# A change to a kernel

A Trainium2 kernel in raw Bass. Each change is traced through the code before it is run; then its result is given, and at the end why.

## The inputs

From the reference program:

~~~python
D_MODEL = 1024
BATCH = 1
SEQ = 256
DEPTH = 4
DEC_BATCH = 8
DEC_SEQ = 16
PAST_LEN = 256
CHUNK = 64
N_MIXERS = 3
N_FOX = (DEPTH + 2) // 3
N_HGRN = (DEPTH + 1) // 3
N_POOL = DEPTH // 3
FOX_HEADS = 16
FOX_HEAD_DIM = D_MODEL // FOX_HEADS
Q_BLOCK = 128
HGRN_HEADS = 8
HGRN_DK = D_MODEL // HGRN_HEADS
HGRN_DV = D_MODEL // HGRN_HEADS
POOL_WINDOWS = (2, 4, 8, 16)
POOL_GROUP = D_MODEL // len(POOL_WINDOWS)
POOL_HIST = max(POOL_WINDOWS) - 1
FFN_HIDDEN = ((8 * D_MODEL + 3 * 256 - 1) // (3 * 256)) * 256
ALPHA = (2 * DEPTH) ** 0.25
BETA = (8 * DEPTH) ** -0.25
LN_EPS = 1e-5
RMS_EPS = 1e-6
kernel_name = 'hybrid_fox_hgrn2_pool_streaming_step'
_drawn_inputs = setup_inputs
def setup_inputs(seed: int = 0) -> dict:
    key = jax.random.key(seed)
    ks = jax.random.split(key, 20)
    nrm = lambda k, shape, s: s * jax.random.normal(k, shape, jnp.float32)
    return {
        'x_prompt': nrm(ks[0], (BATCH, SEQ, D_MODEL), 1.0),
        'x_sample': nrm(ks[1], (DEC_BATCH, DEC_SEQ, D_MODEL), 1.0),
        'cache_fox_k': nrm(ks[2], (N_FOX, DEC_BATCH, PAST_LEN, FOX_HEADS, FOX_HEAD_DIM), 1.0),
        'cache_fox_v': nrm(ks[3], (N_FOX, DEC_BATCH, PAST_LEN, FOX_HEADS, FOX_HEAD_DIM), 1.0),
        'cache_fox_lf': jax.nn.log_sigmoid(3.0 + jax.random.normal(ks[4], (N_FOX, DEC_BATCH, PAST_LEN, FOX_HEADS), jnp.float32)),
        'state_hgrn': nrm(ks[5], (N_HGRN, DEC_BATCH, HGRN_HEADS, HGRN_DK, HGRN_DV), 0.3),
        'cache_pool': nrm(ks[6], (N_POOL, DEC_BATCH, POOL_HIST, D_MODEL), 1.0),
        'w_fox_in': nrm(ks[7], (N_FOX, D_MODEL, 3 * D_MODEL + FOX_HEADS), D_MODEL ** -0.5),
        'b_fox_f': 1.0 + 5.0 * jax.random.uniform(ks[8], (N_FOX, FOX_HEADS), jnp.float32),
        'w_fox_out': nrm(ks[9], (N_FOX, D_MODEL, D_MODEL), BETA * D_MODEL ** -0.5),
        'w_hgrn_in': nrm(ks[10], (N_HGRN, D_MODEL, 4 * D_MODEL), D_MODEL ** -0.5),
        'hgrn_lb': nrm(ks[11], (DEPTH, HGRN_HEADS * HGRN_DK), 1.0),
        'hgrn_norm_g': 1.0 + nrm(ks[12], (N_HGRN, HGRN_DV), 0.1),
        'w_hgrn_out': nrm(ks[13], (N_HGRN, D_MODEL, D_MODEL), BETA * D_MODEL ** -0.5),
        'w_pool': nrm(ks[14], (N_POOL, len(POOL_WINDOWS), POOL_GROUP, POOL_GROUP), BETA * POOL_GROUP ** -0.5),
        'pool_scale': 1.0 + nrm(ks[15], (N_POOL, D_MODEL), 0.1),
        'w_ffn_in': nrm(ks[16], (DEPTH, D_MODEL, 2 * FFN_HIDDEN), D_MODEL ** -0.5),
        'w_ffn_out': nrm(ks[17], (DEPTH, FFN_HIDDEN, D_MODEL), BETA * FFN_HIDDEN ** -0.5),
        'ln_g': 1.0 + nrm(ks[18], (DEPTH, 2, D_MODEL), 0.1),
        'ln_b': nrm(ks[19], (DEPTH, 2, D_MODEL), 0.05),
    }
def setup_inputs(seed=0):
    import zlib
    import numpy as np
    out = dict(_drawn_inputs(seed))
    spreads = {}
    factors = {'cache_fox_lf': 4.432, 'state_hgrn': 4.258, 'hgrn_norm_g': 3.907}
    for name, (base, spread) in spreads.items():
        noise = np.random.default_rng([zlib.crc32(name.encode()), seed]).standard_normal(out[name].shape)
        drawn = base * np.exp(spread * noise) if base else spread * noise
        out[name] = __import__('jax').numpy.asarray(drawn.astype(out[name].dtype))
    for name, factor in factors.items():
        out[name] = (out[name] * factor).astype(out[name].dtype)
    return out
~~~

## The kernel

This version passes the check below. Parts that the changes do not touch are left out, as marked.

~~~python
from contextlib import ExitStack
import concourse.bass as bass
from concourse import mybir
F32 = mybir.dt.float32
F32R = mybir.dt.float32r
I32 = mybir.dt.int32
ALU = mybir.AluOpType
ACT = mybir.ActivationFunctionType
AX_X = mybir.AxisListType.X
D = 1024
P = 128
KD = D // P
SEQ, DB, DT, PAST = 256, 8, 16, 256
NTOK = 3
T = NTOK * P
DEPTH = 4
KINDS = ("fox", "hgrn", "pool")
HEADS, HD = 16, 64
# ... lines 19 to 23 left out
SCALE = HD ** -0.5
# ... lines 25 to 29 left out
WCOLS = 512
# ... lines 31 to 51 left out
def trunk_program(nc, x_prompt, x_sample, cache_fox_k, cache_fox_v, cache_fox_lf, state_hgrn, cache_pool,
# ... lines 53 to 56 left out
    ds = bass.ds
    START, UNITS = phase_starts()
    LN_LAST = 2 * DEPTH - 1
    with ExitStack() as ctx:
        place = {}
        def sb(name, shape, offset, dt=F32):
            size = 4
            for s in shape[1:]:
                size *= s
            size = -(-size // 32) * 32
            place[name] = offset + size
            return nc.alloc_sbuf_tensor_at(name, shape, dt, offset=offset)
        def after(name):
            return place[name]
        def sem(name):
            return ctx.enter_context(nc.semaphore(name))
        base = -(-nc.sbuf_base // 64) * 64
# ... lines 74 to 76 left out
        x_tok = sb("x_tok", [P, NTOK, D], after("w_lo"))
        gb = sb("gb", [P, 2, D], after("x_tok"))
        ident = sb("ident", [P, P], after("gb"))
# ... lines 80 to 86 stand in the diff
        lb_max = sb("lb_max", [P, KD], after("oml_col"))
        lb_sum = sb("lb_sum", [P, KD], after("lb_max"))
        stats = sb("stats", [P, NTOK, 2, 6], after("lb_sum"))
# ... lines 90 to 94 left out
        xT_hi = sb("xT_hi", [P, KD, T], after("t32"), F32R)
        xT_lo = sb("xT_lo", [P, KD, T], after("xT_hi"), F32R)
# ... lines 97 to 103 left out
        kT = sb("kT", [P, KD, T], u0)
        kv_tok = sb("kv_tok", [P, 2, NTOK, D], after("kT"))
# ... lines 106 to 126 stand in the diff
        rcp = sb("rcp", [P, 4, 2], after("rt"))
        k_c0 = sb("k_c0", [P, 2, D], after("rcp"))
        v_c0 = sb("v_c0", [P, 2, D], after("k_c0"))
        k_c1 = sb("k_c1", [P, 2, D], after("v_c0"))
# ... lines 131 to 136 stand in the diff
        p_p = sb("p_p", [P, 4, T], after("sel"))
        pT_p = sb("pT_p", [P, 2, T], after("p_p"))
# ... lines 139 to 177 left out
        ps = ctx.enter_context(nc.psum_tensor("ps", [P, 8, 512], F32))
# ... lines 179 to 184 left out
        const_set = sem("const_set")
        mask_loaded = sem("mask_loaded")
        ident_ready = sem("ident_ready")
# ... lines 188 to 195 left out
        def at(mark, value):
            return mark[0], value + mark[1]
# ... lines 198 to 200 left out
        TR = marks("tr", 2 * DEPTH, {"done": KD, "t32": KD, "hi": KD, "lo": KD},
                   [(k, n) for k in ("t32", "hi", "lo") for n in pooled])
        FFN = marks("ffn", DEPTH, {k: CF for k in ("silu", "h32", "hi", "lo")})
        fox_layers = [i for i in range(DEPTH) if KINDS[i % 3] == "fox"]
        FOX = dict(zip(fox_layers, marks("fox", len(fox_layers), {
            "wf_in": 16, "bf_in": 16, "lfc_in": 16, "wf_hi": 1, "wf_lo": 1, "ev_act": 3, "ev_dve": 3, "fproj": 1, "z": 1,
# ... lines 207 to 215 stand in the diff
            "k2", "k2T", "k2T_ev", "qb", "vm", "sc", "scm", "s1", "s1_ev", "sfin", "sfin_ev", "o", "ss", "rr", "out",
            "st0_in", "st1_in", "upd", "snew", "stored0", "stored1", "pstored0", "pstored1", "oT", "oT_32", "oT_hi", "oT_lo")}
            for i in range(DEPTH) if KINDS[i % 3] == "hgrn"}
        POOL = {i: {k: (sem(f"pool_{k}"), 0) for k in (
            "in", "consts", "hist_T", "hist_ev", "ext", "w", "z", "hi", "lo", "ysc", "stored")}
            for i in range(DEPTH) if KINDS[i % 3] == "pool"}
        y_stored = sem("y_stored")
# ... lines 223 to 228 stand in the diff
                if not iv(c) or m + CU * c >= RING:
                    sync.wait_ge(lo_ready, CU * c + (m - RING + 1))
                for kk in range(2):
                    dst, src = parts(kk)
                    sync.dma_start(dst, src).then_inc(raw_loaded[m % RING], 16)
            def square(w, m, c, u, cols):
                slot = m % RING
                rows = w.rearrange("(u kk p) n -> u kk p n", kk=2, p=P)
# ... lines 237 to 271 left out
        def _(act):
# ... lines 273 to 309 left out
            def fox(i, j):
# ... lines 311 to 315 left out
                nc.scalar.activation(qT[:, 0:4, :], ps[:, 0:4, 0:T], ACT.Copy).then_inc(f["ev_act"][0], 1)
                act.wait_ge(*at(f["wf_in"], 16))
                nc.scalar.activation(wf_hi[:, :, :], wf[:, :, :], ACT.Copy).then_inc(f["wf_hi"][0], 1)
                ahead(m0 + CU)
                with act.Fori(0, 2) as w:
                    for h in range(2):
                        for u in range(CU):
                            w_hi_of(m0 + (2 + h) * CU + RING + u, 2 * w)
                        if h == 0:
                            act.wait_ge(unit_used, 2 * CU * w + (m0 + 3 * CU))
                            nc.scalar.activation(kv_tok[:, ds(w, 1), :, 0:WCOLS],
                                                 ps[:, 0:3, :], ACT.Copy).then_inc(f["ev_act"][0], 1)
                for k in range(0, KD, 2):
                    act.wait_ge(*at(f["kT_done"], k + 1))
                    nc.scalar.activation(kT[:, k, :], ps[:, k, 0:T], ACT.Copy).then_inc(f["kT_a"][0], 1)
                act.wait_ge(*at(f["zma"], 2))
# ... lines 332 to 387 stand in the diff
                    ahead(m0 + CU * c)
                    act.wait_ge(unit_used, m0 + CU * (c + 1))
                    b0 = 4 * (c % 2)
                    h4 = slice(4 * (c % 2), 4 * (c % 2) + 4)
                    cols = slice(WCOLS * (c % 2), WCOLS * (c % 2) + WCOLS)
# ... lines 393 to 396 left out
                    elif c < 4:
                        nc.scalar.activation(sp[:, h4, :], ps[:, b0:b0 + 4, 0:T], ACT.Sigmoid)
                        nc.scalar.activation(sn[:, h4, :], ps[:, b0:b0 + 4, 0:T], ACT.Sigmoid,
                                             scale=-1.0).then_inc(f["ev"][0], 1)
                    elif c < 6:
                        nc.scalar.activation(vg[:, 0, :, cols], ps[:, b0:b0 + 3, :], ACT.Copy).then_inc(f["ev"][0], 1)
                    else:
                        nc.scalar.activation(vg[:, 1, :, cols], ps[:, b0:b0 + 3, :], ACT.Silu).then_inc(f["ev"][0], 1)
                act.wait_ge(*at(f["ev"], 8))
                def head(h2, s):
# ... lines 407 to 410 left out
                    nc.scalar.activation(b_h[:, :], sp[:, ds(h, 1), :], ACT.Ln, bias=lb_col[:, ds(h, 1)],
                                         scale=oml_col[:, ds(h, 1)]).then_inc(f["g"][0], 1)
# ... lines 413 to 423 left out
                    for t in range(NTOK):
                        nc.scalar.activation(sq[:, :], ps[:, 5, t * P:(t + 1) * P], ACT.Square,
                                             accum_out=ss[:, t:t + 1]).then_inc(f["ss"][0], 1)
# ... lines 427 to 474 left out
        def _(dve):
# ... lines 476 to 564 left out
            def fox(i, j):
# ... lines 566 to 596 left out
                ins.then_inc(f["heads8"][0], 1)
                dve.wait_ge(*at(f["lfT_done"], 1))
                V.tensor_scalar(cp[:, :], ps[0:HEADS, 0, 0:SEQ], -1.0 / SCALE, None, ALU.mult).then_inc(f["c_raw"][0], 1)
                V.tensor_scalar(craw[:, :, PAST:], ps[0:HEADS, 0, SEQ:T].rearrange("p (b t) -> p b t", b=DB),
                                -1.0 / SCALE, None, ALU.mult).then_inc(f["c_raw"][0], 1)
                V.tensor_scalar(craw[:, :, 0:PAST], ps[0:HEADS, 4:8, :].rearrange("p a (b t) -> p (a b) t", b=2),
                                -1.0 / SCALE, None, ALU.mult).then_inc(f["c_raw"][0], 1)
                dve.wait_ge(*at(f["c_raw"], 3))
                dve.wait_ge(*at(f["ones"], 1))
                V.tensor_tensor_scan(cp[:, :], ones[:, 0:SEQ], cp[:, :], 0.0, ALU.mult, ALU.add).then_inc(f["c"][0], 1)
                for b in range(DB):
                    V.tensor_tensor_scan(craw[:, b, :], ones[:, :], craw[:, b, :], 0.0, ALU.mult,
                                         ALU.add).then_inc(f["c"][0], 1)
                dve.wait_ge(*at(f["stored"], 16 * 6))
                def prompt_max(it, s):
                    dve.wait_ge(*at(f["scores"], 4 * it + (s + 1)))
                    V.tensor_reduce(mx[:, s, 0:1], ps[:, s, 0:P], AX_X, ALU.max)
                    V.tensor_reduce(mx[:, s, 1:2], ps[:, s, P:T], AX_X, ALU.max).then_inc(f["max"][0], 1)
# ... lines 615 to 685 stand in the diff
                f, m0 = HGR[i], START[i]["mix"]
                V.memset(cut[:, :], 1.0).then_inc(f["consts"][0], 1)
                V.memset(q_blk[:, :, :], 0.0)
                dve.wait_ge(*at(f["consts"], 1))
                V.memset(cut[:, 0:SEQ:P], 0.0)
                V.memset(cut[:, SEQ:T:DT], 0.0).then_inc(f["consts"][0], 1)
# ... lines 692 to 857 left out
        def _(pool):
            G = nc.gpsimd
            def lone_wait():
                pool.wait_ge(rowsT_done, 1)
# ... lines 862 to 864 left out
            def residual(n):
                ln = LN[n]
                pool.wait_ge(gb_loaded, 32 * (n + 1))
                for t in range(NTOK):
                    pool.wait_ge(*at(ln["xn"], t + 1))
                    G.tensor_tensor(x_tok[:, t, :], xn[:, t, :], gb[:, 0, :], ALU.mult).then_inc(ln["gx"][0], 1)
                    pool.wait_ge(*at(ln["gx"], t + 1))
                    G.tensor_tensor(x_tok[:, t, :], x_tok[:, t, :], gb[:, 1, :], ALU.add).then_inc(ln["x"][0], 1)
# ... lines 873 to 875 left out
            def fox(i, j):
                f, m0 = FOX[i], START[i]["mix"]
                if i:
                    pool.wait_ge(unit_used, m0)
# ... lines 880 to 892 stand in the diff
                    pool.dma_start(kp[j].rearrange("b (a p) h d -> p (b a) (h d)", p=P),
                                   kv_tok[:, n, 0:2, :]).then_inc(f["stored"][0], 16)
# ... lines 895 to 903 left out
                pool.dma_start(fox_lf_prompt[j].rearrange("b (a p) h -> p (b a) h", p=P), lf_tok[:, 0:2, :]).then_inc(
                    f["stored"][0], 16)
                pool.dma_start(fox_lf_sample[j].rearrange("b t h -> (b t) h"), lf_tok[:, 2, :]).then_inc(f["stored"][0], 16)
# ... lines 907 to 910 left out
                def stage_q(b, s):
                    cols = ds(DT * b + SEQ, DT)
                    G.tensor_copy(k_new[:, s, :, :], kT[:, :, cols])
                    for e in range(2):
                        ins = G.tensor_tensor(qbd[:, s, :, e, :], qT[:, :, cols],
                                              half[:, e:e + 1].unsqueeze(2).broadcast_to([P, KD, DT]), ALU.mult)
# ... lines 917 to 930 stand in the diff
                pool.dma_start(ng[:, :], hgrn_norm_g[j].partition_broadcast(P)).then_inc(f["ng_in"][0], 16)
                def load_state(h, s):
                    lone_wait()
                    pool.dma_start(S_b[:, s, :, :].unsqueeze(1),
                                   state_hgrn[j][:, ds(h, 1)].rearrange("b o c v -> c o b v")).then_inc(
# ... lines 936 to 938 left out
                G.memset(lmask[:, :, :], 1.0).then_inc(f["pconst"][0], 1)
                G.memset(row_m[:, :], 1.0).then_inc(f["pconst"][0], 1)
                pool.wait_ge(*at(f["pconst"], 2))
                k = 0
                def select(view, pattern, base, mult):
# ... lines 944 to 946 left out
                    G.affine_select(out=view, in_=view, pattern=pattern, compare_op=ALU.is_ge, fill=0.0, base=base,
                                    channel_multiplier=mult).then_inc(f["masks"][0], 1)
# ... lines 949 to 989 left out
            def pooling(i, j):
# ... lines 991 to 999 left out
                pool.wait_ge(*at(f["stored"], 16 * (DB + 1)))
            pool.dma_start(x_tok[:, 0:2, :], x_prompt.rearrange("b (a p) d -> p (b a) d", p=P)).then_inc(x_loaded, 16)
            pool.dma_start(x_tok[:, 2, :], x_sample.rearrange("b t d -> (b t) d")).then_inc(x_loaded, 16)
            pool.dma_start(gb_rows[0:2 * DEPTH, :], ln_g.rearrange("i s d -> (i s) d")).then_inc(rows_loaded, 16)
            pool.dma_start(gb_rows[2 * DEPTH:4 * DEPTH, :], ln_b.rearrange("i s d -> (i s) d")).then_inc(rows_loaded, 16)
            pool.dma_start(lb_rows[:, :], hgrn_lb).then_inc(rows_loaded, 16)
            load_gb(0)
            G.memset(ident[:, :], 0.0).then_inc(const_set, 1)
            G.memset(causal[:, :], 0.0).then_inc(const_set, 1)
            G.memset(new_mask[:, :], 0.0).then_inc(const_set, 1)
            G.memset(half[:, :], 1.0).then_inc(const_set, 1)
            pool.wait_ge(const_set, 4)
            G.affine_select(out=ident[:, :], in_=ident[:, :], compare_op=ALU.not_equal, fill=1.0, base=0,
                            pattern=[[-1, P]], channel_multiplier=1).then_inc(ident_ready, 1)
            G.affine_select(out=causal[:, :], in_=causal[:, :], compare_op=ALU.is_ge, fill=MASKED, base=0,
                            pattern=[[-1, P]], channel_multiplier=1).then_inc(ident_ready, 1)
            G.affine_select(out=half[:, 0:1], in_=half[:, 0:1], compare_op=ALU.is_ge, fill=0.0, base=HD - 1,
# ... lines 1017 to 1023 stand in the diff
            for i in range(DEPTH):
                {"fox": fox, "hgrn": hgrn, "pool": pooling}[KINDS[i % 3]](i, i // 3)
# ... lines 1026 to 1035 left out
            for i in POOL:
                pool.wait_ge(*at(POOL[i]["stored"], 16 * (DB + 1)))
        @block.tensor
        def _(pe):
            mm = nc.tensor.matmul
            def unit_fm(m, c, u, bank0, x_hi, x_lo, wait_x=None):
                slot = m % RING
                pe.wait_ge(lo_ready, CU * c + (m + 1))
                for kk in range(2):
# ... lines 1045 to 1047 left out
                    for n in range(4):
                        cols = slice(kk * WCOLS + n * P, kk * WCOLS + (n + 1) * P)
# ... lines 1050 to 1052 left out
                        last = mm(out, w_lo[:, slot, cols], x_hi[:, k, :], start=False, stop=k == KD - 1)
# ... lines 1054 to 1102 left out
            def fox(i, j):
# ... lines 1104 to 1114 left out
                for t in range(NTOK):
                    out, tt = ps[:, 7, t * HEADS:(t + 1) * HEADS], slice(t * P, (t + 1) * P)
                    for k in range(KD):
                        mm(out, xT_hi[:, k, tt], wf_hi[:, k, :], start=k == 0, stop=False)
                        mm(out, xT_hi[:, k, tt], wf_lo[:, k, :], start=False, stop=False)
                        last = mm(out, xT_lo[:, k, tt], wf_hi[:, k, :], start=False, stop=k == KD - 1)
# ... lines 1121 to 1138 left out
                def p_scores(it, s):
                    pe.wait_ge(*at(f["staged"], 4 * it + (s + 1)))
                    for lo, hi, off, q in ((0, P, 0, 0), (0, SEQ, P, 1)):
                        out = ps[:, s, off:off + hi]
                        mm(out, sel[:, s, :], cp[:, 0:hi], start=True, stop=False, skip_group_check=True)
                        mm(out.unsqueeze(1), q_s[:, s, q * P:(q + 1) * P], kT[:, ds(2 * it + s // 2, 1), 0:hi],
                           start=False, stop=False, skip_group_check=True)
                        last = mm(ps[:, s, off + hi - P:off + hi], ident[:, :], causal[:, :], start=False, stop=True,
                                  skip_group_check=True)
                    last.then_inc(f["scores"][0], 1)
# ... lines 1149 to 1180 stand in the diff
                    ins.then_inc(f["oT"][0], 1)
# ... lines 1182 to 1241 stand in the diff
                for c in range(4):
                    if c >= 2:
# ... lines 1244 to 1252 left out
                def head(h2, s):
# ... lines 1254 to 1260 left out
                    def pairs(t):
                        tt, bank = slice(t * P, (t + 1) * P), 2 * (t % 2)
                        mm(ps[:, bank, 0:P].unsqueeze(1), k_h[:, tt], qT[:, ds(h, 1), tt], start=True, stop=True)
                        for n in range(TILE_LEVELS[t]):
                            side = lev[:, LOFF[n] + t * P:LOFF[n] + (t + 1) * P]
                            last = mm(ps[:, bank + (n + 1) // 4, ((n + 1) % 4) * P:((n + 1) % 4 + 1) * P], side, side,
# ... lines 1267 to 1310 left out
            def pool(i, j):
# ... lines 1312 to 1314 left out
                for k in range(KD):
                    nc.tensor.transpose(ps[:, k, 0:DB * HIST], hist[:, k * P:(k + 1) * P],
                                        ident[0:DB * HIST, 0:DB * HIST]).then_inc(f["hist_T"][0], 1)
                pe.wait_ge(*at(f["hist_ev"], KD))
                for h in range(2):
                    m = m0 + h
                    pe.wait_ge(lo_ready, m + 1)
                    for gg in range(2):
                        g = 2 * h + gg
                        pe.wait_ge(*at(f["lo"], g + 1))
                        for t in range(NTOK):
                            out, tt = ps[:, 4 * h + t, gg * 256:(gg + 1) * 256], slice(t * P, (t + 1) * P)
                            for kk in range(2):
                                cols = slice(kk * WCOLS + gg * 256, kk * WCOLS + (gg + 1) * 256)
                                k = 2 * g + kk
                                mm(out, xT_hi[:, k, tt], w_hi[:, m % RING, cols], start=kk == 0, stop=False)
                                mm(out, xT_hi[:, k, tt], w_lo[:, m % RING, cols], start=False, stop=False)
# ... lines 1332 to 1338 stand in the diff
                                    ident[0:4 * DEPTH, 0:4 * DEPTH])
                ins = nc.tensor.transpose(ps[:, 7, k * DEPTH:(k + 1) * DEPTH], lb_rows[:, k * P:(k + 1) * P],
                                          ident[0:DEPTH, 0:DEPTH])
# ... lines 1342 to 1374 left out
~~~

## The check

Each version is built for the chip and then run in the instruction-level simulator with its race detector on. The run must end, and the outputs must be finite and agree with the reference within bounds. A version can fail by a data race, a semaphore race, a deadlock, NaN or inf, wrong values, a read of memory that it has not written, or a refusal by the build. The simulator fills memory that was never written with NaN and refuses most reads of bytes that still belong to an earlier tile. The race detector takes semaphore waits and drains, with what follows from them, as order. Queue order serves between TensorE's matmuls and transposes, except in the row-tile case below; on another engine it does not order a compute instruction's write after an earlier compute instruction's read, whatever the distance. It also counts as data races, when nothing orders them, two engines on one PSUM bank and 32-partition quadrant, reads included; two matmuls from different row tiles of one tiling mode into one bank and quadrant; and two Pool instructions in which different Q7 cores both read or both write the same 16 partitions, the cores being counted from each operand's start partition. A wait on an engine's compute instruction covers its earlier compute instructions. Most reads of SBUF or PSUM bytes last written under another tensor's name are refused, padding included.

## Change 1, to the kernel above

~~~diff
--- before.py
+++ after.py
@@ -80,7 +80,8 @@
         causal = sb("causal", [P, P], after("ident"))
         new_mask = sb("new_mask", [P, DT], after("causal"))
         half = sb("half", [P, 2], after("new_mask"))
-        gbT = sb("gbT", [P, KD, 4 * DEPTH], after("half"))
+        own = sb("own", [P, 2, HD], after("half"))
+        gbT = sb("gbT", [P, KD, 4 * DEPTH], after("own"))
         lbT = sb("lbT", [P, KD, DEPTH], after("gbT"))
         lb_col = sb("lb_col", [P, KD], after("lbT"))
         oml_col = sb("oml_col", [P, KD], after("lb_col"))
@@ -106,21 +107,21 @@
         o_tok = kv_tok[:, 0, 0:2, :]
         craw = sb("craw", [HEADS, DB, PAST + DT], after("kv_tok"))
         cp = sb("cp", [HEADS, SEQ], after("craw"))
-        wf = sb("wf", [P, KD, HEADS], after("cp"))
-        wf_hi = sb("wf_hi", [P, KD, HEADS], after("wf"), F32R)
+        wf_hi = sb("wf_hi", [P, KD, HEADS], after("cp"), F32R)
         wf_lo = sb("wf_lo", [P, KD, HEADS], after("wf_hi"), F32R)
-        heads8 = sb("heads8", [HEADS, 2, P], after("wf"))
+        heads8 = sb("heads8", [HEADS, 2, P], after("cp"))
         bf = sb("bf", [P, HEADS], after("wf_lo"))
         z = sb("z", [P, NTOK, HEADS], after("bf"))
         za = sb("za", [P, NTOK, HEADS], after("z"))
         zm = sb("zm", [P, NTOK, HEADS], after("za"))
         lf_tok = sb("lf_tok", [P, NTOK, HEADS], after("zm"))
-        lfc = sb("lfc", [P, DB * 2, HEADS], after("lf_tok"))
-        qbd = sb("qbd", [P, 2, KD, 2, DT], after("lfc"))
+        qbd = sb("qbd", [P, 2, KD, 2, DT], after("lf_tok"))
         k_new = sb("k_new", [P, 2, KD, DT], after("qbd"))
         p_s = sb("p_s", [P, 2, T], after("k_new"))
         pT_s = sb("pT_s", [P, 2, T], after("p_s"))
-        mx = sb("mx", [P, 4, 2], after("pT_s"))
+        x_s = sb("x_s", [P, 2, P], after("pT_s"))
+        o_s = sb("o_s", [P, 4, DT], after("x_s"))
+        mx = sb("mx", [P, 4, 2], after("o_s"))
         nmx = sb("nmx", [P, 4, 2], after("mx"))
         rs = sb("rs", [P, 4, 2], after("nmx"))
         rt = sb("rt", [P, 4], after("rs"))
@@ -131,6 +132,8 @@
         v_c1 = sb("v_c1", [P, 2, D], after("k_c1"))
         ktc = sb("ktc", [P, KD, PAST], after("v_c1"))
         ones = sb("ones", [HEADS, PAST + DT], after("v_c1"))
+        wf = sb("wf", [P, KD, HEADS], after("ones"))
+        lfc = sb("lfc", [P, DB * 2, HEADS], after("wf"))
         k_c, v_c = (k_c0, k_c1), (v_c0, v_c1)
         q_s = sb("q_s", [P, 4, SEQ], after("v_c0"))
         sel = sb("sel", [HEADS, 4, P], after("q_s"))
@@ -207,9 +210,9 @@
             "zma": 2, "ze": 1, "zl": 1, "lf": 1, "kT_done": KD, "kT_a": KD // 2, "kT_d": KD // 2, "lfT_done": 1,
             "ones": 1, "heads8": 1, "c_raw": 3, "c": 1 + DB,
             **{k: HEADS for k in ("staged", "scores", "max", "nmax", "exp", "rcp", "pT", "pT_ev", "o", "o_ev")},
-            "oT": KD, "oT_32": KD, "oT_hi": KD, "oT_lo": KD, "kv0": 32 * (DB // 2), "kv1": 32 * (DB // 2), "qst": DB,
+            "oT": KD, "oT_32": KD, "oT_hi": KD, "oT_lo": KD, **{k: 16 * (DB // 2) for k in ("k0", "k1", "v0", "v1")}, "qst": DB,
             **{k: 2 * DB for k in ("ktr", "kt_a", "kt_d", "s_scores", "s_max", "s_nmax", "s_exp", "s_sum", "s_rcp",
-                                   "s_p", "s_pT", "s_pT_ev", "s_o", "s_o_hi", "s_o_lo")},
+                                   "s_pT", "s_pT_ev", "s_o", "s_x", "s_xT", "s_half", "s_os", "s_hi", "s_lo")},
             "stored": 16 * 6})))
         HGR = {i: {k: (sem(f"hgrn_{k}"), 0) for k in (
             "consts", "pconst", "masks", "ng_in", "ev", "gate", "g", "k", "b", "sub", "abs", "expl", "expb", "lq", "qe",
@@ -223,6 +226,20 @@
         block = ctx.enter_context(nc.Block())
         def iv(x):
             return isinstance(x, int)
+        def pipeline(eng, total, step, ahead=0, behind=0):
+            def run(i, s):
+                step(i, s, (lambda d: 0 <= 4 * i + s + d < total) if iv(i) else (lambda d: True))
+            for s in range(4):
+                run(0, s)
+            last = total // 4 - (1 if ahead else 0)
+            with eng.Fori(1, last) as i:
+                for s in range(4):
+                    run(i, s)
+            for i in range(last, total // 4):
+                for s in range(4):
+                    run(i, s)
+            for s in range(behind):
+                run(total // 4, s)
         @block.sync
         def _(sync):
             def load(m, c, parts):
@@ -332,56 +349,44 @@
                 nc.scalar.activation(za[:, :, :], za[:, :, :], ACT.Exp, scale=-1.0).then_inc(f["ze"][0], 1)
                 act.wait_ge(*at(f["ze"], 1))
                 nc.scalar.activation(z[:, :, :], za[:, :, :], ACT.Ln, bias=1.0).then_inc(f["zl"][0], 1)
-                with act.Fori(0, 4) as it:
-                    for s in range(4):
+                def prompt(it, s, live):
+                    if live(0):
                         act.wait_ge(*at(f["nmax"], 4 * it + (s + 1)))
-                        nc.scalar.activation(p_p[:, s, 0:P], ps[:, s, 0:P], ACT.Exp, bias=nmx[:, s, 0:1],
-                                             scale=SCALE, accum_out=rs[:, s, 0:1])
-                        nc.scalar.activation(p_p[:, s, P:T], ps[:, s, P:T], ACT.Exp, bias=nmx[:, s, 1:2],
-                                             scale=SCALE, accum_out=rs[:, s, 1:2]).then_inc(f["exp"][0], 1)
-                        if s >= 1:
-                            prompt_pT(f, it, s - 1)
-                    prompt_pT(f, it, 3)
+                        for q, lo, hi in ((0, 0, P), (1, P, T)):
+                            ins = nc.scalar.activation(p_p[:, s, lo:hi], ps[:, s, lo:hi], ACT.Exp, bias=nmx[:, s, q:q + 1],
+                                                       scale=SCALE, accum_out=rs[:, s, q:q + 1])
+                        ins.then_inc(f["exp"][0], 1)
+                    if live(-1):
+                        act.wait_ge(*at(f["pT"], 4 * it + s))
+                        nc.scalar.activation(pT_p[:, (s - 1) % 2, :], ps[:, 4 + (s - 1) % 2, 0:T],
+                                             ACT.Copy).then_inc(f["pT_ev"][0], 1)
+                pipeline(act, HEADS, prompt, behind=1)
                 transposed(f["oT"], f["oT_32"], f["oT_lo"], width=SEQ)
-                with act.Fori(0, 4) as it:
-                    for t in range(4):
-                        sample_k(f, it, t)
-                        if t >= 1:
-                            sample_exp(f, it, t - 1)
-                            if t >= 2:
-                                sample_o(f, it, t - 2)
-                    sample_exp(f, it, 3)
-                    sample_o(f, it, 2)
-                    sample_o(f, it, 3)
+                def keys(it, s):
+                    hf = s % 2
+                    act.wait_ge(*at(f["ktr"], 4 * it + (s + 1)))
+                    nc.scalar.activation(ktc[:, 4 * hf:4 * hf + 2, :],
+                                         ps[:, 2 * hf, :].rearrange("p (g s) -> p g s", g=2),
+                                         ACT.Copy).then_inc(f["kt_a"][0], 1)
+                def sample(it, s, live):
+                    if iv(it) and 4 * it + s == 0:
+                        keys(0, 0)
+                    if live(1):
+                        keys(it, s + 1)
+                    if live(-1):
+                        act.wait_ge(*at(f["s_pT"], 4 * it + s))
+                        nc.scalar.activation(pT_s[:, (s - 1) % 2, :], ps[:, 6, 0:T], ACT.Copy).then_inc(f["s_pT_ev"][0], 1)
+                    if live(0):
+                        hf, bank = s % 2, 4 + s % 2
+                        act.wait_ge(*at(f["s_nmax"], 4 * it + (s + 1)))
+                        nc.scalar.activation(p_s[:, hf, 0:PAST], ps[:, bank, 0:PAST], ACT.Exp, bias=nmx[:, hf, 0:1],
+                                             scale=SCALE, accum_out=rs[:, hf, 0:1])
+                        nc.scalar.activation(p_s[:, hf, ds(2 * DT * it + (DT * (s // 2) + PAST), DT)],
+                                             ps[:, bank, PAST:PAST + DT], ACT.Exp, bias=nmx[:, hf, 0:1],
+                                             scale=SCALE, accum_out=rs[:, hf, 1:2]).then_inc(f["s_exp"][0], 1)
+                pipeline(act, 2 * DB, sample, ahead=1, behind=1)
                 ahead(START[i]["out"])
                 ahead(START[i]["out"] + CU)
-            def prompt_pT(f, it, s):
-                act.wait_ge(*at(f["pT"], 4 * it + (s + 1)))
-                nc.scalar.activation(pT_p[:, s % 2, :], ps[:, 4 + s % 2, 0:T], ACT.Copy).then_inc(f["pT_ev"][0], 1)
-            def sample_k(f, it, t):
-                hf = t % 2
-                act.wait_ge(*at(f["ktr"], 4 * it + (t + 1)))
-                nc.scalar.activation(ktc[:, 4 * hf:4 * hf + 2, :], ps[:, 0, :].rearrange("p (g s) -> p g s", g=2),
-                                     ACT.Copy).then_inc(f["kt_a"][0], 1)
-            def sample_exp(f, it, t):
-                hf, bank = t % 2, 2 + t % 2
-                b16 = 32 * it + (16 * (t // 2) + PAST)
-                act.wait_ge(*at(f["s_nmax"], 4 * it + (t + 1)))
-                nc.scalar.activation(p_s[:, hf, 0:PAST], ps[:, bank, 0:PAST], ACT.Exp, bias=nmx[:, hf, 0:1],
-                                     scale=SCALE, accum_out=rs[:, hf, 0:1])
-                nc.scalar.activation(p_s[:, hf, ds(b16, DT)], ps[:, bank, PAST:PAST + DT], ACT.Exp,
-                                     bias=nmx[:, hf, 0:1], scale=SCALE,
-                                     accum_out=rs[:, hf, 1:2]).then_inc(f["s_exp"][0], 1)
-            def sample_o(f, it, t):
-                hf, bank = t % 2, 6 + t % 2
-                b16 = 32 * it + (16 * (t // 2) + SEQ)
-                act.wait_ge(*at(f["s_o"], 4 * it + (t + 1)))
-                for e in range(2):
-                    rows = slice(HD * e, HD * e + HD)
-                    ins = nc.scalar.activation(
-                        xT_hi[rows, 4 * hf:4 * hf + 4, ds(b16, DT)],
-                        ps[rows, bank, 0:P].rearrange("p (g e q) -> p g e q", g=4, e=2)[:, :, e, :], ACT.Copy)
-                ins.then_inc(f["s_o_hi"][0], 1)
             def hgrn(i, j):
                 f, m0 = HGR[i], START[i]["mix"]
                 for c in range(8):
@@ -615,71 +620,72 @@
                     dve.wait_ge(*at(f["max"], 4 * it + (s + 1)))
                     V.tensor_scalar(nmx[:, s, :], mx[:, s, :], -SCALE, None, ALU.mult).then_inc(f["nmax"][0], 1)
                 def prompt_out(it, s):
+                    z = s % 4
                     dve.wait_ge(*at(f["exp"], 4 * it + (s + 1)))
-                    V.reciprocal(rcp[:, s, :], rs[:, s, :]).then_inc(f["rcp"][0], 1)
+                    V.reciprocal(rcp[:, z, :], rs[:, z, :]).then_inc(f["rcp"][0], 1)
                     dve.wait_ge(*at(f["rcp"], 4 * it + (s + 1)))
                     dve.wait_ge(*at(f["o"], 4 * it + (s + 1)))
                     for q in range(2):
                         ins = V.tensor_scalar(o_tok[:, q, ds(4 * HD * it + HD * s, HD)],
                                               ps[:, 6 + s % 2, q * HD:(q + 1) * HD],
-                                              rcp[:, s, q:q + 1], None, ALU.mult)
+                                              rcp[:, z, q:q + 1], None, ALU.mult)
                     ins.then_inc(f["o_ev"][0], 1)
-                with dve.Fori(0, 4) as it:
-                    for s in range(4):
+                def prompt(it, s, live):
+                    if live(0):
                         prompt_max(it, s)
-                        if s >= 2:
-                            prompt_out(it, s - 2)
-                    prompt_out(it, 2)
-                    prompt_out(it, 3)
+                    if live(-2):
+                        prompt_out(it, s - 2)
+                pipeline(dve, HEADS, prompt, behind=2)
                 split(f["oT_32"], f["oT_hi"], f["oT_lo"], SEQ)
-                def sample_k(it, t):
-                    hf = t % 2
-                    dve.wait_ge(*at(f["ktr"], 4 * it + (t + 1)))
+                def keys(it, s):
+                    hf = s % 2
+                    dve.wait_ge(*at(f["ktr"], 4 * it + (s + 1)))
                     V.tensor_copy(ktc[:, 4 * hf + 2:4 * hf + 4, :],
-                                  ps[:, 1, :].rearrange("p (g s) -> p g s", g=2)).then_inc(f["kt_d"][0], 1)
-                def sample_max(it, t):
-                    hf = t % 2
-                    dve.wait_ge(*at(f["s_scores"], 4 * it + (t + 1)))
+                                  ps[:, 2 * hf + 1, :].rearrange("p (g s) -> p g s", g=2)).then_inc(f["kt_d"][0], 1)
+                def sample_max(it, s):
+                    hf = s % 2
+                    dve.wait_ge(*at(f["s_scores"], 4 * it + (s + 1)))
                     V.memset(p_s[:, hf, PAST:T], 0.0)
-                    V.tensor_reduce(mx[:, hf, 0:1], ps[:, 2 + hf, 0:PAST + DT], AX_X, ALU.max).then_inc(f["s_max"][0], 1)
-                    dve.wait_ge(*at(f["s_max"], 4 * it + (t + 1)))
+                    V.tensor_reduce(mx[:, hf, 0:1], ps[:, 4 + hf, 0:PAST + DT], AX_X,
+                                    ALU.max).then_inc(f["s_max"][0], 1)
+                    dve.wait_ge(*at(f["s_max"], 4 * it + (s + 1)))
                     V.tensor_scalar(nmx[:, hf, 0:1], mx[:, hf, 0:1], -SCALE, None, ALU.mult).then_inc(f["s_nmax"][0], 1)
-                def sample_p(it, t):
-                    hf = t % 2
-                    dve.wait_ge(*at(f["s_exp"], 4 * it + (t + 1)))
+                def own_head(it, s):
+                    hf = s % 2
+                    dve.wait_ge(*at(f["s_exp"], 4 * it + (s + 1)))
                     V.tensor_tensor(rt[:, hf:hf + 1], rs[:, hf, 0:1], rs[:, hf, 1:2], ALU.add).then_inc(f["s_sum"][0], 1)
-                    dve.wait_ge(*at(f["s_sum"], 4 * it + (t + 1)))
+                    dve.wait_ge(*at(f["s_sum"], 4 * it + (s + 1)))
                     V.reciprocal(rcp[:, hf, 0:1], rt[:, hf:hf + 1]).then_inc(f["s_rcp"][0], 1)
-                    dve.wait_ge(*at(f["s_rcp"], 4 * it + (t + 1)))
-                    V.tensor_scalar(p_s[:, hf, :], p_s[:, hf, :], rcp[:, hf, 0:1], None,
-                                    ALU.mult).then_inc(f["s_p"][0], 1)
-                def sample_pT(it, t):
-                    hf = t % 2
-                    dve.wait_ge(*at(f["s_pT"], 4 * it + (t + 1)))
-                    V.tensor_copy(pT_s[:, hf, :], ps[:, 4 + hf, 0:T]).then_inc(f["s_pT_ev"][0], 1)
-                def sample_o(it, t):
-                    hf = t % 2
-                    b16 = 32 * it + (16 * (t // 2) + SEQ)
-                    dve.wait_ge(*at(f["s_o_hi"], 4 * it + (t + 1)))
-                    for e in range(2):
-                        rows = slice(HD * e, HD * e + HD)
-                        dst = (slice(4 * hf, 4 * hf + 4), ds(b16, DT))
-                        ins = V.tensor_tensor(
-                            xT_lo[rows, dst[0], dst[1]],
-                            ps[rows, 6 + hf, 0:P].rearrange("p (g e q) -> p g e q", g=4, e=2)[:, :, e, :],
-                            xT_hi[rows, dst[0], dst[1]].bitcast(F32), ALU.subtract)
-                    ins.then_inc(f["s_o_lo"][0], 1)
-                with dve.Fori(0, 4) as it:
-                    for t in range(4):
-                        sample_k(it, t)
-                        sample_max(it, t)
-                        if t >= 1:
-                            sample_pT(it, t - 1)
-                        sample_p(it, t)
-                        if t >= 1:
-                            sample_o(it, t - 1)
-                    sample_pT(it, 3)
-                    sample_o(it, 3)
+                    dve.wait_ge(*at(f["s_rcp"], 4 * it + (s + 1)))
+                    dve.wait_ge(*at(f["s_o"], 4 * it + (s + 1)))
+                    V.scalar_tensor_tensor(out=x_s[:, hf, :], in0=ps[:, 7, 0:P], scalar=rcp[:, hf, 0:1],
+                                           in1=own[:, :, :].rearrange("p e d -> p (e d)"), op0=ALU.mult,
+                                           op1=ALU.mult).then_inc(f["s_x"][0], 1)
+                def fold(it, s):
+                    hf = s % 2
+                    dst = (slice(4 * hf, 4 * hf + 4), ds(2 * DT * it + (DT * (s // 2) + SEQ), DT))
+                    pair = ps[:, 7, P:2 * P].rearrange("p (g e q) -> p g e q", g=4, e=2)
+                    dve.wait_ge(*at(f["s_xT"], 4 * it + (s + 1)))
+                    V.tensor_copy(o_s[:, :, :], pair[:, :, 0, :]).then_inc(f["s_half"][0], 1)
+                    dve.wait_ge(*at(f["s_half"], 4 * it + (s + 1)))
+                    V.tensor_tensor(o_s[:, :, :], o_s[:, :, :], pair[:, :, 1, :], ALU.add).then_inc(f["s_os"][0], 1)
+                    dve.wait_ge(*at(f["s_os"], 4 * it + (s + 1)))
+                    V.tensor_copy(xT_hi[:, dst[0], dst[1]], o_s[:, :, :]).then_inc(f["s_hi"][0], 1)
+                    dve.wait_ge(*at(f["s_hi"], 4 * it + (s + 1)))
+                    V.tensor_tensor(xT_lo[:, dst[0], dst[1]], o_s[:, :, :], xT_hi[:, dst[0], dst[1]].bitcast(F32),
+                                    ALU.subtract).then_inc(f["s_lo"][0], 1)
+                def sample(it, s, live):
+                    if live(-2):
+                        fold(it, s - 2)
+                    if iv(it) and 4 * it + s == 0:
+                        keys(0, 0)
+                    if live(1):
+                        keys(it, s + 1)
+                    if live(0):
+                        sample_max(it, s)
+                    if live(-1):
+                        own_head(it, s - 1)
+                pipeline(dve, 2 * DB, sample, ahead=1, behind=2)
                 ahead(START[i]["out"])
                 ahead(START[i]["out"] + CU)
             def hgrn(i, j):
@@ -880,13 +886,17 @@
                 pool.dma_start(wf[:, :, :], w_fox_in[j][:, 3 * D:].rearrange("(k p) h -> p k h", p=P)).then_inc(f["wf_in"][0], 16)
                 pool.dma_start(bf[:, :], b_fox_f[j].partition_broadcast(P)).then_inc(f["bf_in"][0], 16)
                 pool.dma_start(lfc[:, :, :], cache_fox_lf[j].rearrange("b (a p) h -> p (b a) h", p=P)).then_inc(f["lfc_in"][0], 16)
-                def load_cache(b, s):
+                def load_k(b, s):
                     lone_wait()
-                    for dst, src in ((k_c[s], cache_fox_k), (v_c[s], cache_fox_v)):
-                        pool.dma_start(dst[:, :, :].unsqueeze(1),
-                                       src[j][ds(b, 1)].rearrange("o (a p) h d -> p o a (h d)", p=P)).then_inc(
-                                           f[f"kv{s}"][0], 16)
-                load_cache(0, 0)
+                    pool.dma_start(k_c[s][:, :, :].unsqueeze(1),
+                                   cache_fox_k[j][ds(b, 1)].rearrange("o (a p) h d -> p o a (h d)", p=P)).then_inc(
+                                       f[f"k{s}"][0], 16)
+                def load_v(b, s):
+                    pool.dma_start(v_c[s][:, :, :].unsqueeze(1),
+                                   cache_fox_v[j][ds(b, 1)].rearrange("o (a p) h d -> p o a (h d)", p=P)).then_inc(
+                                       f[f"v{s}"][0], 16)
+                load_k(0, 0)
+                load_v(0, 0)
                 pool.wait_ge(*at(f["ev_act"], 3))
                 pool.wait_ge(*at(f["ev_dve"], 3))
                 for n, (kp, ks) in enumerate(((fox_k_prompt, fox_k_sample), (fox_v_prompt, fox_v_sample))):
@@ -917,14 +927,18 @@
                     ins.then_inc(f["qst"][0], 1)
                 stage_q(0, 0)
                 stage_q(1, 1)
-                pool.wait_ge(*at(f["oT_lo"], KD))
-                load_cache(1, 1)
-                with pool.Fori(0, 3) as it:
+                pool.wait_ge(*at(f["oT"], KD))
+                load_k(1, 1)
+                load_v(1, 1)
+                with pool.Fori(1, 4) as it:
                     for s in range(2):
-                        pool.wait_ge(*at(f["s_scores"], 4 * it + (2 * s + 2)))
-                        stage_q(2 * it + (s + 2), s)
-                        pool.wait_ge(*at(f["s_o"], 4 * it + (2 * s + 2)))
-                        load_cache(2 * it + (s + 2), s)
+                        pool.wait_ge(*at(f["ktr"], 4 * it + (2 * s - 2)))
+                        load_k(2 * it + s, s)
+                        pool.wait_ge(*at(f["s_scores"], 4 * it + (2 * s - 2)))
+                        stage_q(2 * it + s, s)
+                        lone_wait()
+                        pool.wait_ge(*at(f["s_o"], 4 * it + (2 * s - 2)))
+                        load_v(2 * it + s, s)
             def hgrn(i, j):
                 f, m0 = HGR[i], START[i]["mix"]
                 pool.wait_ge(unit_used, m0)
@@ -1017,7 +1031,15 @@
                             pattern=[[0, 1]], channel_multiplier=-1).then_inc(ident_ready, 1)
             G.affine_select(out=half[:, 1:2], in_=half[:, 1:2], compare_op=ALU.is_ge, fill=0.0, base=-HD,
                             pattern=[[0, 1]], channel_multiplier=1).then_inc(ident_ready, 1)
-            pool.wait_ge(ident_ready, 4)
+            G.memset(own[:, :, :], 1.0).then_inc(const_set, 1)
+            pool.wait_ge(const_set, 5)
+            G.affine_select(out=own[:, 0, :], in_=own[:, 0, :], compare_op=ALU.is_ge, fill=0.0, base=DT - 1,
+                            pattern=[[0, HD]], channel_multiplier=-1).then_inc(ident_ready, 1)
+            G.affine_select(out=own[:, 1, :], in_=own[:, 1, :], compare_op=ALU.is_ge, fill=0.0, base=-DT,
+                            pattern=[[0, HD]], channel_multiplier=1).then_inc(ident_ready, 1)
+            pool.wait_ge(ident_ready, 6)
+            for g in range(1, 4):
+                pool.dma_start(own[2 * DT * g:2 * DT * g + 2 * DT, :, :], own[0:2 * DT, :, :]).then_inc(mask_loaded, 16)
             for h in range(KD):
                 pool.dma_start(new_mask[DT * h:DT * h + DT, :], causal[0:DT, 0:DT]).then_inc(mask_loaded, 16)
             pool.wait_ge(rowsT_done, 1)
@@ -1149,32 +1171,27 @@
                 def p_turn(it, s):
                     pe.wait_ge(*at(f["exp"], 4 * it + (s + 1)))
                     for n in range(3):
-                        ins = nc.tensor.transpose(ps[:, 4 + s % 2, n * P:(n + 1) * P], p_p[:, s, n * P:(n + 1) * P],
+                        ins = nc.tensor.transpose(ps[:, 4 + s % 2, n * P:(n + 1) * P], p_p[:, s % 4, n * P:(n + 1) * P],
                                                   ident[:, :])
                     ins.then_inc(f["pT"][0], 1)
-                def p_out(it, s):
+                def p_out(it, s, reuse):
                     pe.wait_ge(*at(f["pT_ev"], 4 * it + (s + 1)))
-                    if s >= 2:
+                    if reuse:
                         pe.wait_ge(*at(f["o_ev"], 4 * it + (s - 1)))
                     pT, bank, cols = pT_p[:, s % 2, :], 6 + s % 2, ds(4 * HD * it + HD * s, HD)
                     mm(ps[:, bank, 0:HD], pT[:, 0:P], kv_tok[:, 1, 0, cols], start=True, stop=True)
                     mm(ps[:, bank, HD:2 * HD], pT[:, P:2 * P], kv_tok[:, 1, 0, cols], start=True, stop=False)
                     mm(ps[:, bank, HD:2 * HD], pT[:, 2 * P:T], kv_tok[:, 1, 1, cols], start=False, stop=True).then_inc(
                         f["o"][0], 1)
-                with pe.Fori(0, 4) as it:
-                    p_scores(it, 0)
-                    p_scores(it, 1)
-                    p_turn(it, 0)
-                    p_scores(it, 2)
-                    p_out(it, 0)
-                    p_turn(it, 1)
-                    p_scores(it, 3)
-                    p_out(it, 1)
-                    p_turn(it, 2)
-                    p_out(it, 2)
-                    p_turn(it, 3)
-                    p_out(it, 3)
-                    pe.wait_ge(*at(f["o_ev"], 4 * it + 4))
+                def prompt(it, s, live):
+                    if live(0):
+                        p_scores(it, s)
+                    if live(-1):
+                        p_turn(it, s - 1)
+                    if live(-2):
+                        p_out(it, s - 2, live(-4))
+                pipeline(pe, HEADS, prompt, behind=2)
+                pe.wait_ge(*at(f["o_ev"], HEADS))
                 for k in range(KD):
                     for t in range(2):
                         ins = nc.tensor.transpose(ps[:, k, t * P:(t + 1) * P], o_tok[:, t, k * P:(k + 1) * P], ident[:, :])
@@ -1182,60 +1199,72 @@
                 pe.wait_ge(*at(f["c"], 1 + DB))
                 pe.wait_ge(*at(f["heads8"], 1))
                 pe.wait_ge(*at(f["oT_lo"], KD))
-                def s_keys(it, t):
-                    b2, hf = t // 2, t % 2
+                def s_keys(it, s):
+                    b2, hf = (s // 2) % 2, s % 2
                     if hf == 0:
-                        pe.wait_ge(*at(f[f"kv{b2}"], 32 * it + 32))
+                        pe.wait_ge(*at(f[f"k{b2}"], 16 * it + 16 * (s // 4 + 1)))
                     for g in range(4):
                         for n in range(2):
                             ins = nc.tensor.transpose(
-                                ps[:, g // 2, (g % 2) * PAST + n * P:(g % 2) * PAST + (n + 1) * P],
+                                ps[:, 2 * hf + g // 2, (g % 2) * PAST + n * P:(g % 2) * PAST + (n + 1) * P],
                                 k_c[b2][:, n, (4 * hf + g) * P:(4 * hf + g + 1) * P], ident[:, :])
                     ins.then_inc(f["ktr"][0], 1)
-                def s_scores(it, t):
-                    b2, hf, bank = t // 2, t % 2, 2 + t % 2
+                def s_scores(it, s):
+                    b2, hf, bank = s // 2, s % 2, 4 + s % 2
                     if hf == 0:
                         pe.wait_ge(*at(f["qst"], 2 * it + (b2 + 1)))
-                    pe.wait_ge(*at(f["kt_a"], 4 * it + (t + 1)))
-                    pe.wait_ge(*at(f["kt_d"], 4 * it + (t + 1)))
+                    pe.wait_ge(*at(f["kt_a"], 4 * it + (s + 1)))
+                    pe.wait_ge(*at(f["kt_d"], 4 * it + (s + 1)))
                     for g in range(4):
                         rows, k = slice(32 * g, 32 * g + 32), 4 * hf + g
                         q = qbd[:, b2, k, :, :].rearrange("p e q -> p (e q)")
                         mm(ps[rows, bank, 0:PAST], q, ktc[:, k, :], start=True, stop=False, skip_group_check=True)
+                    for g in range(4):
+                        rows, k = slice(32 * g, 32 * g + 32), 4 * hf + g
+                        q = qbd[:, b2, k, :, :].rearrange("p e q -> p (e q)")
                         mm(ps[rows, bank, PAST:PAST + DT], q, k_new[:, b2, k, :], start=False, stop=False,
                            skip_group_check=True)
                     mm(ps[:, bank, PAST:PAST + DT], ident[:, :], new_mask[:, :], start=False, stop=False,
                        skip_group_check=True)
                     mm(ps[:, bank, 0:PAST + DT].unsqueeze(1), heads8[:, hf, :], craw[:, ds(2 * it + b2, 1), :],
                        start=False, stop=True, skip_group_check=True).then_inc(f["s_scores"][0], 1)
-                def s_turn(it, t):
-                    hf = t % 2
-                    pe.wait_ge(*at(f["s_p"], 4 * it + (t + 1)))
+                def s_turn(it, s):
+                    pe.wait_ge(*at(f["s_exp"], 4 * it + (s + 1)))
                     for n in range(3):
-                        ins = nc.tensor.transpose(ps[:, 4 + hf, n * P:(n + 1) * P], p_s[:, hf, n * P:(n + 1) * P], ident[:, :])
+                        ins = nc.tensor.transpose(ps[:, 6, n * P:(n + 1) * P], p_s[:, s % 2, n * P:(n + 1) * P], ident[:, :])
                     ins.then_inc(f["s_pT"][0], 1)
-                def s_out(it, t):
-                    b2, hf = t // 2, t % 2
-                    pe.wait_ge(*at(f["s_pT_ev"], 4 * it + (t + 1)))
-                    if t >= 2:
-                        pe.wait_ge(*at(f["s_o_lo"], 4 * it + (t - 1)))
-                    for g in range(4):
-                        k = 4 * hf + g
-                        out, cols = ps[:, 6 + hf, 32 * g:32 * g + 32], slice(k * P, (k + 1) * P)
-                        for n in range(3):
+                def s_out(it, s, reuse):
+                    b2, hf = (s // 2) % 2, s % 2
+                    if hf == 0:
+                        pe.wait_ge(*at(f[f"v{b2}"], 16 * it + 16 * (s // 4 + 1)))
+                    pe.wait_ge(*at(f["s_pT_ev"], 4 * it + (s + 1)))
+                    if reuse:
+                        pe.wait_ge(*at(f["s_os"], 4 * it + s))
+                    for n in range(3):
+                        for g in range(4):
+                            cols = slice((4 * hf + g) * P, (4 * hf + g + 1) * P)
                             v = kv_tok[:, 1, 2, cols] if n == 2 else v_c[b2][:, n, cols]
-                            last = mm(out, v, pT_s[:, hf, n * P + 32 * g:n * P + 32 * g + 32], start=n == 0, stop=n == 2)
+                            last = mm(ps[32 * g:32 * g + 32, 7, 0:P], pT_s[:, hf, n * P + 32 * g:n * P + 32 * g + 32], v,
+                                      start=n == 0, stop=n == 2, skip_group_check=True)
                     last.then_inc(f["s_o"][0], 1)
-                with pe.Fori(0, 4) as it:
-                    for t in range(4):
-                        s_keys(it, t)
-                        s_scores(it, t)
-                        if t >= 1:
-                            s_turn(it, t - 1)
-                            s_out(it, t - 1)
-                    s_turn(it, 3)
-                    s_out(it, 3)
-                    pe.wait_ge(*at(f["s_o_lo"], 4 * it + 4))
+                def s_fold(it, s):
+                    pe.wait_ge(*at(f["s_x"], 4 * it + (s + 1)))
+                    nc.tensor.transpose(ps[:, 7, P:2 * P], x_s[:, s % 2, :], ident[:, :]).then_inc(f["s_xT"][0], 1)
+                def sample(it, s, live):
+                    if live(-2):
+                        s_fold(it, s - 2)
+                    if iv(it) and 4 * it + s == 0:
+                        s_keys(0, 0)
+                    if live(1):
+                        s_keys(it, s + 1)
+                    if live(-1):
+                        s_turn(it, s - 1)
+                    if live(0):
+                        s_scores(it, s)
+                    if live(-1):
+                        s_out(it, s - 1, live(-2))
+                pipeline(pe, 2 * DB, sample, ahead=1, behind=2)
+                pe.wait_ge(*at(f["s_lo"], 2 * DB))
                 out_product(i)
             def hgrn(i, j):
                 f, m0 = HGR[i], START[i]["mix"]
@@ -1332,7 +1361,7 @@
                                 last = mm(out, xT_lo[:, k, tt], w_hi[:, m % RING, cols], start=False, stop=kk == 1)
                     last.then_inc(unit_used, 1)
             pe.wait_ge(ident_ready, 2)
-            pe.wait_ge(mask_loaded, 16 * KD)
+            pe.wait_ge(mask_loaded, 16 * (KD + 3))
             pe.wait_ge(rows_loaded, 48)
             for k in range(KD):
                 nc.tensor.transpose(ps[:, 6, k * 4 * DEPTH:(k + 1) * 4 * DEPTH], gb_rows[:, k * P:(k + 1) * P],
~~~

### Trace

1. The hunks, in order.
 - Layout: `own` [P,2,HD] (512 bytes) goes in before `gbT`. `wf` and `lfc` move behind `ones`, over `ktc`. `heads8` starts at `after("cp")`. `x_s` and `o_s` are new.
 - Marks: `kv0/kv1` become `k0,k1,v0,v1`. `s_p,s_o_hi,s_o_lo` go; `s_x,s_xT,s_half,s_os,s_hi,s_lo` come.
 - `pipeline` is new. ACT, DVE and PE prompt and sample loops are recast over it.
 - Pool: separate `load_k`/`load_v`, an earlier start (`oT` in place of `oT_lo`), and `Fori(1, 4)`.
 - Constants: `own` is built, with three more DMAs on `mask_loaded`; PE waits for 16*(KD+3).
 - PE: keys use banks 0-3, scores 4/5, turn 6, output and fold 7.

2. Layout. `ones` is 272*4 = 1088 bytes, `wf` 512, `lfc` 1024: 2624, inside `ktc`'s 8192. Are `wf` or `lfc` still needed when `ktc` is written? ACT and DVE write `ktc` only after `ktr`, which PE raises after waiting for `c`, `heads8` and `oT_lo`. The projection, lf and scan phases are behind that. `q_s`+`sel`+`p_p`+`pT_p` take 4096+2048+6144+3072 = 15360, below the 16384 of `k_c1`+`v_c1`, so they stop before `wf`. `heads8` (1024) covers `wf_hi`+`wf_lo` as before. The fox area loses 1536 and gains 1280; the base gains 512. The full total cannot be formed, but growth is small.

3. `own`. The memset brings `const_set` to 5, awaited. Half 0 keeps 15-p >= 0, half 1 keeps p-16 >= 0. The selects are awaited (`ident_ready` 6) before rows 0:32 are copied to 32, 64 and 96. DMAs on `mask_loaded` number 3+8 = 11, and PE waits for 176, the full sum, so no partial count serves. Does DVE see `own` complete? Its first read follows `s_o`, raised by PE after that wait.

4. `pipeline` for prompt: total 16, `last` 4, trips 0, then 1..3, then `run(4, 0..1)`. At `run(4,0)`, `live(0)` is false, `live(-1)` gives 15 and `live(-2)` gives 14; `run(4,1)` gives only 15 for -2. Sample: `last` 3, trips 1,2 symbolic, trip 3 plain, so keys for unit 16 are suppressed. At trip 1, s=0, the lowest index is 4-4 = 0, so always-true is right.

5. Prompt on head h. PE: scores(h), turn(h-1), out(h-2). Bank h%4 is reused after turn(h-2) awaited `exp` h-1, covering h-4. Bank 4+h%2 in turn(h) follows out(h-2), which awaited `pT_ev` h-1. In out, with s=-2, `o_ev` 4*it-3 is the count that frees head h-2's bank. `pT_p` is rewritten by ACT after `pT` h+1, and PE issued out(h-2) before turn(h).
 DVE same-engine reuse: `rcp[z]` was read four heads back. The preceding `o` wait stands on PE's `o_ev` wait, which covers it. `mx` is covered by the `exp` wait; `rs` on ACT by `nmax`, which follows the old reciprocal. Python's -1%4 = 3 and -2%4 = 2 match the slots.

6. Pool loads. `load_k(1,1)` overwrites `q_s`, `sel`, `p_p`, `pT_p`. Is `oT` KD enough? PE raises it after `o_ev` HEADS and all its reads of these; ACT and DVE work feeding them is behind that. Then it=1, s=0: `ktr` 2 frees `k_c0` (units 0,1), `s_scores` 2 frees `qbd` slot 0, `s_o` 2 frees `v_c0`. For it=3, s=1 the values are 12, right for batch 7 replacing batch 5. Loads are four per semaphore, 64, and each is issued after PE awaited the previous 16 of its own semaphore.
 `s_keys` with s=4 waits 16*it+32, the load of batch 2it+2; s=2 waits 16*it+16. `s_out` starts at s=-1: hf is 1, so no load wait is needed.
 `lone_wait` now stands before the `s_o` wait rather than straight before `load_v`. It is only the `rowsT_done` wait, already met; its other purpose is not shown.

7. Sample circularity at step h. PE: fold(h-2), keys(h+1), turn(h-1), scores(h), out(h-1). DVE: fold(h-2), keys(h+1), max(h), own_head(h-1). ACT: keys(h+1), pT(h-1), exp(h). PE fold needs `s_x` from DVE's previous step, raised after PE's previous out. PE turn needs exp(h-1), from ACT's previous step. Scores(h) need keys(h), evacuated a step earlier. Out(h-1) needs ACT's pT(h-1), which comes before exp(h), and `s_os` h-1, first in DVE's step. Pool must give `load_k(2,0)` by step 3; it needs only `ktr` 2. `load_k(3,1)`, needed at step 5, lies behind `s_o` 2, raised at step 2. No cycle appears.

8. Sample PSUM. Keys(u) reuse banks two units old, whose `kt_a`/`kt_d` scores(u-2) awaited. Scores(h) follow turn(h-1)'s `s_exp`. Bank 6 follows `s_pT_ev`. Bank 7 has PE write, DVE read, PE transpose, DVE read: edges `s_o`, `s_x`, `s_xT`, `s_os`, and the next out waits `s_os` = u. At u=0 no reuse wait exists, but `oT_lo` KD cleared the old readers. Output strips 32g start each own quadrant, and the Trainium skill's PSUM page makes clearing per bank and quadrant, so the interleaved n/g order keeps each sum. All these use K=128, hence one row tile. The scores split likewise starts each quadrant once, then lets the second columns overwrite and accumulate.

9. SBUF reuse in sample. `p_s` memset(h) follows `s_scores` h+1, issued after turn(h-1). `pT_s` rewrite follows `s_pT`, after out(u-2). `o_s` is suspicious: the subtract of fold(u-1) reads it and fold(u) overwrites it on DVE without a direct `s_lo` wait. Yet fold(u) waits `s_xT`, PE waited `s_x` of u, and own_head(u) was issued after that subtract, so it is covered. `rcp[hf]` for u follows `s_xT` of u-2, past its reader. `x_s` is rewritten after `s_o` u+1, past fold(u-2).

10. Values. Rows are 32g+16e+q, columns (e,d); `own` keeps the matching half, `rcp` is per row. After transposing, adding e=0 and e=1 halves adds a masked zero. Destination for u=4it-2: 32it-16+256, batch 2it-1. Each vector op has one PSUM tensor input, as the PSUM page of the Trainium skill requires. F32R copies then exact residual follow the earlier scheme. Out product waits `s_lo` 16.

11. Weighing. No fault was reached. The riskiest access is the `o_s` rewrite, closed by the `s_x`/`s_xT` chain, with bank 7 next, closed by `s_os`. Left over are the unshown purpose of `lone_wait` and the unprinted layout. The forecast is a pass.

Verdict before the run: it passes the check (chance of passing: 83 in 100).

### Result

The version passed the check.

## Why change 1 passed

A near version was refused by the build:

~~~text
AssertionError: tensor_tensor: in0 and in1 cannot both be in PSUM; an instruction reads at most one non-scalar input from PSUM (copy one to SBUF first)
  line 233, in pipeline: run(0, s)
  line 231, in run: step(i, s, (lambda d: 0 <= 4 * i + s + d < total) if iv(i) else (lambda d: True))
  line 677, in sample: fold(it, s - 2)
  line 669, in fold: V.tensor_tensor(o_s[:, :, :], pair[:, :, 0, :], pair[:, :, 1, :], ALU.add).then_inc(f["s_os"][0], 1)
~~~

From that version to this one:

~~~diff
--- before.py
+++ after.py
@@ -213,5 +213,5 @@
             "oT": KD, "oT_32": KD, "oT_hi": KD, "oT_lo": KD, **{k: 16 * (DB // 2) for k in ("k0", "k1", "v0", "v1")}, "qst": DB,
             **{k: 2 * DB for k in ("ktr", "kt_a", "kt_d", "s_scores", "s_max", "s_nmax", "s_exp", "s_sum", "s_rcp",
-                                   "s_pT", "s_pT_ev", "s_o", "s_x", "s_xT", "s_os", "s_hi", "s_lo")},
+                                   "s_pT", "s_pT_ev", "s_o", "s_x", "s_xT", "s_half", "s_os", "s_hi", "s_lo")},
             "stored": 16 * 6})))
         HGR = {i: {k: (sem(f"hgrn_{k}"), 0) for k in (
@@ -667,5 +667,7 @@
                     pair = ps[:, 7, P:2 * P].rearrange("p (g e q) -> p g e q", g=4, e=2)
                     dve.wait_ge(*at(f["s_xT"], 4 * it + (s + 1)))
-                    V.tensor_tensor(o_s[:, :, :], pair[:, :, 0, :], pair[:, :, 1, :], ALU.add).then_inc(f["s_os"][0], 1)
+                    V.tensor_copy(o_s[:, :, :], pair[:, :, 0, :]).then_inc(f["s_half"][0], 1)
+                    dve.wait_ge(*at(f["s_half"], 4 * it + (s + 1)))
+                    V.tensor_tensor(o_s[:, :, :], o_s[:, :, :], pair[:, :, 1, :], ALU.add).then_inc(f["s_os"][0], 1)
                     dve.wait_ge(*at(f["s_os"], 4 * it + (s + 1)))
                     V.tensor_copy(xT_hi[:, dst[0], dst[1]], o_s[:, :, :]).then_inc(f["s_hi"][0], 1)
@@ -891,5 +893,4 @@
                                        f[f"k{s}"][0], 16)
                 def load_v(b, s):
-                    lone_wait()
                     pool.dma_start(v_c[s][:, :, :].unsqueeze(1),
                                    cache_fox_v[j][ds(b, 1)].rearrange("o (a p) h d -> p o a (h d)", p=P)).then_inc(
@@ -936,4 +937,5 @@
                         pool.wait_ge(*at(f["s_scores"], 4 * it + (2 * s - 2)))
                         stage_q(2 * it + s, s)
+                        lone_wait()
                         pool.wait_ge(*at(f["s_o"], 4 * it + (2 * s - 2)))
                         load_v(2 * it + s, s)
~~~

The place that could most easily have broken is `fold`, which adds the two 64-column halves of the transposed output. Both halves are views of one PSUM bank: `pair = ps[:, 7, P:2 * P]...`.

The near version added them in one instruction, with `pair[:, :, 0, :]` and `pair[:, :, 1, :]` as inputs. The build refused it: "in0 and in1 cannot both be in PSUM". The rule comes from that message. The Trainium skill's PSUM page gives the same limit and adds that trn2 reads the second input as zeros without an error. On a chip that add would therefore lose the e=1 half (not run).

This version first runs `V.tensor_copy(o_s[:, :, :], pair[:, :, 0, :])`, raises `s_half` and waits for it. Then it adds `o_s` in SBUF to `pair[:, :, 1, :]`, one PSUM input. The `s_half` wait orders the same-engine write before the read.

The later rewrite of `o_s` is ordered too. `fold(u)` waits for `s_xT` u+1, PE waited for `s_x` u+1, and DVE issued `own_head(u)` after `fold(u-1)`. After a fold, bank 7 is written again, by the next `s_out`, only after the wait on `s_os`, raised by the add that reads it last. The `scalar_tensor_tensor` that multiplies by `own` and writes `x_s` has one PSUM input as well, `ps[:, 7, 0:P]`.

The trace in hindsight. The forecast was right. Step 10 decided it, with one PSUM tensor input per vector op; steps 8 and 9 closed bank 7 and `o_s`.

Step 6 is false in "`load_k(1,1)` overwrites `q_s`, `sel`, `p_p`, `pT_p`". `k_c1` holds 8192 bytes: `q_s` 4096, `sel` 2048 and the first 2048 of `p_p`. The other 4096 of `p_p` and all of `pT_p` lie under `v_c1`, written by `load_v(1,1)`. The same `oT` wait covers both.

Step 8 is false in "All these use K=128". The last scores matmul, `heads8` with `craw`, contracts 16 partitions, starting at partition 0.

The result settles the space total and the `lone_wait` doubt for the check; the space total rested on left-out lines.

To carry over. When a fold or pairwise sum moves onto a matmul result, check that each VectorE instruction takes at most one tensor input from PSUM, and that a copy to SBUF put in for this is awaited before the add reads it.
